# A change to a kernel

A Trainium2 kernel in raw Bass. Each change is traced through the code before it is run; then its result is given, and at the end why.

## The inputs

From the reference program:

~~~python
D_MODEL = 2048
BATCH = 1
SEQ = 256
DEPTH = 1
POOL_WIDTH = D_MODEL // 2
POOL_WINDOWS = (2, 4, 8, 16)
N_POOL_GROUPS = len(POOL_WINDOWS)
POOL_GROUP = POOL_WIDTH // N_POOL_GROUPS
N_Q_HEADS = 16
N_KV_HEADS = 4
GROUP = N_Q_HEADS // N_KV_HEADS
HEAD_DIM = D_MODEL // N_Q_HEADS
NSA_WIDTH = N_Q_HEADS * HEAD_DIM
KV_WIDTH = N_KV_HEADS * HEAD_DIM
CMP_BLOCK = 32
CMP_STRIDE = 16
CMP_HIDDEN = 2 * HEAD_DIM
SEL_BLOCK = 64
N_SEL = 16
WINDOW = 512
Q_BLOCK = 128
ROPE_THETA = 10000.0
EPS = 1e-6
NEG = -1e30
FORCE = 1e6
N_BRANCHES = 2
IN_SPLITS = (POOL_WIDTH, POOL_WIDTH, NSA_WIDTH, KV_WIDTH, KV_WIDTH, KV_WIDTH, KV_WIDTH,
             KV_WIDTH, KV_WIDTH, NSA_WIDTH, 3 * N_Q_HEADS)
D_IN = sum(IN_SPLITS)
FOX_HEADS = 8
FOX_HEAD_DIM = 128
FOX_WIDTH = FOX_HEADS * FOX_HEAD_DIM
ATTN_BLOCK = 128
MLSTM_HEADS = 4
MLSTM_QK_DIM = 128
MLSTM_V_DIM = 256
MLSTM_QK_WIDTH = MLSTM_HEADS * MLSTM_QK_DIM
MLSTM_V_WIDTH = MLSTM_HEADS * MLSTM_V_DIM
MLSTM_CONV = 4
def setup_inputs(seed=0):
    out = dict(first_inputs(seed))
    for name, value in second_inputs(seed + 1).items():
        if name != "x":
            out[name + "_2"] = value
    return out
def setup_inputs(seed=0):
    import zlib
    import numpy as np
    out = dict(_drawn_inputs(seed))
    spreads = {}
    factors = {'cmp_pe_k': 8.0,
     'cmp_pe_v': 3.001,
     'b_merge': 22.689,
     'mlstm_conv_b_2': 6.068,
     'mlstm_i_bias_2': 64.0,
     'fox_out_norm_w_2': 9.419,
     'mlstm_out_norm_w_2': 9.397,
     'norm2_w_2': 9.888,
     'final_norm_w_2': 7.703}
    for name, (base, spread) in spreads.items():
        noise = np.random.default_rng([zlib.crc32(name.encode()), seed]).standard_normal(out[name].shape)
        drawn = base * np.exp(spread * noise) if base else spread * noise
        out[name] = __import__('jax').numpy.asarray(drawn.astype(out[name].dtype))
    for name, factor in factors.items():
        out[name] = (out[name] * factor).astype(out[name].dtype)
    return out
~~~

## The kernel

This version passes the check below. Parts that the changes do not touch are left out, as marked.

~~~python
from contextlib import ExitStack
import numpy as np
import concourse.bass as bass
from concourse import mybir
ALU = mybir.AluOpType
ACT = mybir.ActivationFunctionType
AX = mybir.AxisListType
F32 = mybir.dt.float32
F32R = mybir.dt.float32r
U32 = mybir.dt.uint32
P = 128
T = 256
TB = T // P
D = 2048
KC = D // P
# ... lines 16 to 18 left out
RING = 4
# ... lines 20 to 22 left out
NG = len(WINDOWS)
# ... lines 24 to 30 left out
PH, NK, TOPK = 8, 128, 16
HK = PH * TOPK
# ... lines 33 to 37 left out
HALF = NK // 2
CHOOSE_G, MAKE_G, LATE_G = 7, 9, 4
# ... lines 40 to 52 left out
    at = sum(GATE_COUNT[0:slot - EARLY])
    return range(at, at + GATE_COUNT[slot - EARLY])
assert len(GATE_COUNT) == HALF - EARLY and sum(GATE_COUNT) == 64
TRACK = 8
# ... lines 57 to 65 left out
FIRST_PARAMS = 128 + KC
# ... lines 67 to 69 left out
CELL_AT = ((1, 1, 4, 4), (2, 3, 5, 6))
CONV_UNIT = 5
PARAMS = [("ident", 128), ("norm1", KC), ("mask", 256), ("cos", 256), ("sin", 256), ("ccos", NC4), ("csin", NC4),
# ... lines 73 to 79 stand in the diff
    at, out = 0, {}
    for name, width in table:
        out[name] = (at, width)
# ... lines 83 to 85 left out
    at, out = 0, {}
# ... lines 87 to 91 left out
    at, out = 0, {}
# ... lines 93 to 109 left out
    at, out = [1] * 4, {}
    for name, n in PHASES:
        out[name] = tuple(at)
        at = [a + f for a, f in zip(at, fills_per_bank(name, n))]
    return out
def build_two_blocks(nc, x, stream, cmpw, params, stage1, mixw_in, fnw1, fnw, gates_dram, out):
# ... lines 116 to 120 left out
    with ExitStack() as ctx:
        def sb(name, shape, dt=F32):
            return ctx.enter_context(nc.sbuf_tensor(name, shape, dt))
        def sem(name):
            return ctx.enter_context(nc.semaphore(name))
        bank = [ctx.enter_context(nc.psum_tensor(f"bank{b}", [P, 512], F32)) for b in range(8)]
# ... lines 127 to 132 left out
        ghi = sb("ghi", [P, 2, T], F32R)
        glo = sb("glo", [P, 2, T], F32R)
# ... lines 135 to 138 left out
        token_scale = sb("token_scale", [P, T])
        ones = sb("ones", [P, P])
        def prm(name, a=0, b=None):
            o, w = PO[name]
            return par[:, o + a:o + (w if b is None else b)]
# ... lines 144 to 146 left out
        def region(a, n):
            return R[:, a:a + n]
# ... lines 149 to 208 left out
        sc_at = HALF * T
        scores = region(sc_at, 4096).rearrange("p (u n) -> p u n", n=NK)
        cand = region(sc_at, 4096).rearrange("p (b h c) -> p b h c", b=TB, h=PH)
        onehots = region(sc_at, 4096).rearrange("p (b h k j) -> p b h k j", b=TB, h=PH, k=TOPK)
        topv = region(sc_at + 4096, 512).rearrange("p (u k) -> p u k", k=TOPK)
        topi = region(sc_at + 4608, 512).bitcast(U32).rearrange("p (u k) -> p u k", k=TOPK)
        topf = region(sc_at + 5120, 512).rearrange("p (u k) -> p u k", k=TOPK)
        finv = region(sc_at + 5632, 256).rearrange("p (b h k) -> p b h k", b=TB, h=PH)
        fini = region(sc_at + 5888, 256).bitcast(U32).rearrange("p (b h k) -> p b h k", b=TB, h=PH)
        fab_u = region(sc_at + 6144, 512).bitcast(U32).rearrange("p (s b c) -> p s b c", s=2, b=TB)
# ... lines 219 to 230 stand in the diff
        roots = st[:, 260:264]
        scales = st[:, 264:268]
        one = st[:, 300:302]
        rstd2, half_rstd2 = st[:, 268:270], st[:, 270:272]
        both_weights = st[:, 272:288]
        act_in = [region(HALF * T + 7936, 2 * T), region(HALF * T, 2 * T)]
# ... lines 237 to 251 left out
        junk = [prm("cos"), prm("sin")]
        zs = st[:, 208:224].rearrange("p (b h) -> p b h", b=TB)
        rowst = st[0:8, 224:232]
        slot_full = [sem(f"slot_full{s}") for s in range(2)]
        raw_free = [sem(f"raw_free{s}") for s in range(2)]
        hi_ready = [sem(f"hi_ready{s}") for s in range(2)]
# ... lines 258 to 264 stand in the diff
        params_in, stage1_in, fnw_in, out_done = (sem(n) for n in (
            "params_in", "stage1_in", "fnw_in", "out_done"))
        x_block, few_params, one_set, x1_weighted, x2_back = [sem("x_block0"), sem("x_block1")], sem("few_params"), sem("one_set"), \
            sem("x1_weighted"), sem("x2_back")
        gelu_done, rstd3_ready, acts_scaled = sem("gelu_done"), sem("rstd3_ready"), sem("acts_scaled")
        weights_ready, diagonal_ready, scale_turned, scale_ready, rstd2_ready = (
            sem(n) for n in ("weights_ready", "diagonal_ready", "scale_turned", "scale_ready", "rstd2_ready"))
        sq_done, ms_ready, rt_done, xn_ready, turned = (sem(n) for n in (
            "sq_done", "ms_ready", "rt_done", "xn_ready", "turned"))
        (gbr_copied, gbr_turned, gates_ready, pooled, z_ready, y_pool, silu_done, swapped, roped, kb_ready, hid_copied, hid_turned,
         hid_silu, kc_ready, kc_copied, kc_roped, vc_ready, vc_copied) = (sem(n) for n in (
             "gbr_copied", "gbr_turned", "gates_ready", "pooled", "z_ready", "y_pool", "silu_done", "swapped", "roped",
             "kb_ready", "hid_copied", "hid_turned", "hid_silu", "kc_ready", "kc_copied", "kc_roped", "vc_ready", "vc_copied"))
        vc_zeroed = sem("vc_zeroed")
        cw_high, cw_split, kb_summed, kb_high = (sem(n) for n in ("cw_high", "cw_split", "kb_summed", "kb_high"))
        (scores_ready, scores_read, max_ready, exp_done, probs_ready, probsT_ready, probsT_copied, o_done,
         o_read) = (sem(n) for n in (
             "scores_ready", "scores_read", "max_ready", "exp_done", "probs_ready", "probsT_ready",
             "probsT_copied", "o_done", "o_read"))
        halved, tanh_done, branch_weighed = sem("halved"), sem("tanh_done"), sem("branch_weighed")
        merged_ready, x1_ready, x2_ready, fnw1_in = (sem(n) for n in (
            "merged_ready", "x1_ready", "x2_ready", "fnw1_in"))
        branch_high, branch_split = sem("branch_high"), sem("branch_split")
        y_high, y_split = sem("y_high"), sem("y_split")
        (row_e, row_l, row_y, rows_ready, nat_ready, nat_copied, a_ready,
         conv_done, conv_silu, q_ready, knat_ready, knat_copied, av_ready, C_ready, C_copied) = (sem(n) for n in (
# ... lines 291 to 293 left out
        (f_scores, f_read, f_max, f_exp, f_T, f_copied, f_o, f_oread) = (sem(n) for n in (
            "f_scores", "f_read", "f_max", "f_exp", "f_T", "f_copied", "f_o", "f_oread"))
        (m_scores, m_max, m_exp, m_sm, m_T, m_copied, m_num, m_read) = (sem(n) for n in (
            "m_scores", "m_max", "m_exp", "m_sm", "m_T", "m_copied", "m_num", "m_read"))
        mo_sig, cells, head_sq, head_ms, head_rt = (sem(n) for n in (
            "mo_sig", "cells", "head_sq", "head_ms", "head_rt"))
        (qs_ready, qs_copied, gate_arg, gate_exp, chosen_ready, chosenT, chosenT_copied) = (
            sem(n) for n in ("qs_ready", "qs_copied", "gate_arg", "gate_exp", "chosen_ready",
                             "chosenT", "chosenT_copied"))
        hot_ready, hot_used = sem("hot_ready"), sem("hot_used")
        g_kept, g_weighted = sem("g_kept"), sem("g_weighted")
        gated = [sem("gated0"), sem("gated1")]
        acts_high, acts_split = ([sem(f"{n}{s}") for s in range(2)] for n in ("acts_high", "acts_split"))
        x3_ready, x3_bank, rstd_ready = (sem(n) for n in ("x3_ready", "x3_bank", "rstd_ready"))
        x3_weighted = [sem("x3_weighted0"), sem("x3_weighted1")]
        result = [sem("result0"), sem("result1")]
        dve_step, act_step, pool_step = sem("dve_step"), sem("act_step"), sem("pool_step")
        def stepper(eng, s):
            n = [0]
            def step(ins):
                n[0] += 1
                ins.then_inc(s, 1)
                eng.wait_ge(s, n[0])
# ... lines 317 to 333 left out
        def gate_block(j, n):
            return G[:, :, bass.ds(j, n), :]
# ... lines 336 to 360 left out
        def _(pe):
            mm = nc.tensor.matmul
# ... lines 363 to 427 left out
            def row_slot(to, s, t, low_parts, beside=False):
                for n, (x_, w) in enumerate(((hTh, whi), (hTl, whi), (hTh, wlo))):
                    if n == 2:
                        low_parts()
                    for kk in range(4):
# ... lines 433 to 435 left out
                        src = (ghi, glo, ghi)[n] if beside and kk < 2 else x_
# ... lines 437 to 480 left out
            for s_ in (*bank_free, *gated, *slot_used):
                pe.sem_inc(s_, 1)
# ... lines 483 to 778 left out
            keysT = prm("keysT").rearrange("p (s n) -> p s n", s=2)
# ... lines 780 to 796 left out
            def turn_chosen():
                for b in range(TB):
                    pe.wait_ge(chosen_ready, b + 1)
                    for s in range(3):
                        last = nc.tensor.transpose(bank[4 + b][:, s * P:(s + 1) * P], chosen[:, b, s, :], ident)
                    last.then_inc(chosenT, 1)
            for s in range(RING):
                t_slot("peer_u0", 0, s, lambda k: key_scores(2 * PH - 2 + s) if s < 2 and k == KC // 2 else None)
            phase_t("peer_u0", 1, CHOOSE_G - 1)
            for s in range(RING):
                t_slot("peer_u0", CHOOSE_G - 1, s, lambda k: turn_chosen() if s == RING - 1 and k == KC // 2 else None)
            pe.wait_ge(chosenT_copied, 1)
            pe.sem_inc(hot_used, 2)
            def token_gates(groups, k):
                every = KC // (4 * len(groups))
                if k % every == every - 1:
                    n, c = divmod(k // every, 4)
                    m = groups[n]
                    if c == 0:
                        pe.wait_ge(g_kept, m + 1)
# ... lines 817 to 823 stand in the diff
            for slot in range(EARLY, HALF):
                groups = groups_of(slot)
                t_slot("peer_u0", *divmod(slot, RING), (lambda k: token_gates(groups, k)) if groups else None)
            def expert_values(half, i, first, last_group, slots=RING):
                name = f"peer_v{half}"
                for s in range(slots):
                    t = s % 2
                    pe.wait_ge(hi_ready[t], rounded(name, i, s))
                    pe.wait_ge(acts_split[t], acts(half, i, s))
                    pe.wait_ge(raw_free[t], consumed(name, i, s))
                    for b in ((1, 0) if first and s == 0 else (0, 1)):
# ... lines 835 to 838 left out
                        for n, (x_, w) in enumerate(((ghi, whi), (ghi, wlo), (glo, whi))):
                            for c in range(4):
                                last = mm(bank[4 * b + c][:], x_[:, t, ts_], w[t][:, c * 512:(c + 1) * 512],
# ... lines 842 to 844 left out
            def last_values(name, i):
                pe.wait_ge(raw_free[1], consumed(name, i, 3))
                pe.wait_ge(acts_split[1], acts(1, i, 3))
# ... lines 848 to 853 left out
            for half in range(2):
# ... lines 855 to 862 left out
                else:
                    pe.wait_ge(g_kept, 4 + T // 4)
# ... lines 865 to 876 left out
        def _(act):
            step = stepper(act, act_step)
            A = nc.scalar.activation
            def split(name, i, s):
# ... lines 881 to 884 left out
                A(whi[t][:, 0:w], raw[t][:, 0:w], ACT.Copy).then_inc(hi_ready[t], 1)
# ... lines 886 to 911 left out
            def phase_n(name, dst, between=None, started=False, ahead=None, scale=1.0):
                def evac(g):
                    act.wait_ge(slot_used[1], multiplied(name, g, 3))
                    A(dst[:, g, 0, :], bank[2 * (g % 2)][:], ACT.Copy, scale=scale).then_inc(bank_free[2 * (g % 2)], 1)
# ... lines 916 to 943 left out
            def hidden_high(n):
                act.wait_ge(cw_full[n % 2], 16 * (n // 2 + 1))
                A(cw_hi[n % 2][:], cw[n % 2], ACT.Copy).then_inc(cw_high, 1)
            def key_high(v, a):
                act.wait_ge(kb_summed, 2 * v + a + 1)
                A(kb[v][:, a * CS:(a + 1) * CS, 0, :], kb_sum[a], ACT.Copy).then_inc(kb_high, 1)
# ... lines 950 to 968 left out
            A(gbr_rows, bank[5][0:48, 0:T], ACT.Copy).then_inc(gbr_copied, 1)
            for b in range(4):
                act.wait_ge(bank_free[b], B0["in_n"][b])
            def swap_halves(j):
# ... lines 973 to 975 left out
                src = pT[:, KS0 + 2 * j:KS0 + 2 * j + 2, :]
                A(buf[0:64], src[64:128], ACT.Copy)
                A(buf[64:128], src[0:64], ACT.Copy).then_inc(swapped, 1)
            def copy_hidden(v):
                act.wait_ge(cw_used[1], RING * (v + 1))
                A(hid_rows[v], bank[6 + v][0:2 * NC4, 0:CH], ACT.Copy).then_inc(hid_copied, 1)
# ... lines 982 to 990 left out
            for n in range(4 * RING):
# ... lines 992 to 1008 left out
                if n == 6:
# ... lines 1010 to 1012 left out
                    A(kcS[64:128], bank[4][0:64, 0:NC4], ACT.Copy).then_inc(kc_copied, 1)
# ... lines 1014 to 1017 left out
                if n == 14:
                    act.wait_ge(vc_ready, 1)
                    act.wait_ge(vc_zeroed, 1)
                    A(vcs[0:NCMP, :], bank[5][0:NCMP, :], ACT.Copy).then_inc(vc_copied, 1)
# ... lines 1022 to 1032 left out
            def nsa_copy(u):
# ... lines 1034 to 1038 left out
                A(PcT[0:NCMP, a, :], bank[4 + a][0:NCMP, 0:P], ACT.Copy).then_inc(probsT_copied, 1)
# ... lines 1040 to 1080 left out
            for j in range(4):
                A(y_hi[:, 2 * j:2 * j + 2, :], pT[:, U0 + 2 * j:U0 + 2 * j + 2, :], ACT.Copy).then_inc(y_high, 1)
            def branch_high_part(j):
                A(hTh[:, 2 * j:2 * j + 2, :], pT[:, GN0 + 2 * j:GN0 + 2 * j + 2, :], ACT.Copy).then_inc(branch_high, 1)
# ... lines 1085 to 1094 left out
            def first_high(i, s):
                if s == 3:
                    act.wait_ge(merged_ready, 1)
                    A(ghi[:], gate0[:, 0:2, :], ACT.Copy).then_inc(branch_high, 1)
            def merged_high(j):
                act.wait_ge(merged_ready, j + 1)
                A(hTh[:, 2 * j:2 * j + 2, :], gate0[:, 2 * j:2 * j + 2, :], ACT.Copy).then_inc(branch_high, 1)
# ... lines 1102 to 1109 left out
            def square_part(v, b, g):
# ... lines 1111 to 1114 left out
                src = (xres[:, b] if v == 0 else scr_of[1][:, b * D:(b + 1) * D])[:, g * 512:(g + 1) * 512]
                A(squared[:, 8 * v + 4 * b + g, :], src, ACT.Square, accum_out=half_sq[:, v, b, g:g + 1]).then_inc(sq_done, 1)
# ... lines 1117 to 1142 left out
            for n in range(1, 4 * RING):
                if n + 1 < 4 * RING:
                    split("in2_t", *divmod(n + 1, RING))
                else:
# ... lines 1147 to 1152 stand in the diff
            def gate_rows(g, s):
                if g == 0 and s == 3:
                    act.wait_ge(row_y, 1)
# ... lines 1156 to 1167 left out
            def mix_evac(n):
                if n < len(MIX):
                    name, i, s = MIX[n]
                    if name == "in2_n" and s == 3:
                        act.wait_ge(slot_used[1], multiplied(name, i, 3))
                        if i < 2:
                            A(vN2[:, 2 + i, 0, :], bank[0][:], ACT.Copy, scale=rstd2[:, 0:1]).then_inc(bank_free[0], 1)
# ... lines 1175 to 1182 left out
            A(natc[:, 0:36], bank[4][:, 0:36], ACT.Copy).then_inc(nat_copied, 1)
# ... lines 1184 to 1195 left out
            def fox_copy(u):
# ... lines 1197 to 1200 left out
                A(PT2[:, a, 0:n], bank[6 + a][:, 0:n], ACT.Copy).then_inc(f_copied, 1)
# ... lines 1202 to 1216 left out
            A(knat, bank[7][:].rearrange("p (h d) -> p h d", h=MH), ACT.Copy).then_inc(knat_copied, 1)
# ... lines 1218 to 1222 left out
            def m_copy(u):
# ... lines 1224 to 1227 left out
                A(SmT[:, a, :], bank[6 + a][:, 0:P], ACT.Copy).then_inc(m_copied, 1)
# ... lines 1229 to 1294 left out
            for n in range(1, 2 * PH):
# ... lines 1296 to 1303 left out
                if n == 2:
                    act.wait_ge(scale_turned, 2)
                    A(token_scale[:], bank[7][:, 0:T], ACT.Copy).then_inc(scale_ready, 1)
            def scaled_in(half, p):
                i, b = divmod(p, 2)
                if f"peer_u{half}" in SUMMED:
                    act.wait_ge(acts_scaled, HALF // 2 * (half if len(SUMMED) == 2 else 0) + p + 1)
# ... lines 1311 to 1313 left out
            def gelu_early(p):
                A(gate_block(2 * p, 2), scaled_in(0, p).rearrange("p (j g t) -> p g j t", j=2, t=4),
                  ACT.Gelu).then_inc(gelu_done, 1)
            for slot in range(EARLY):
                split("peer_u0", *divmod(slot + 1, RING))
                if slot < 2:
                    copy_scores(2 * PH - 2 + slot)
                if slot == EARLY - 1:
                    act.wait_ge(chosenT, TB)
                    for b in range(TB):
                        last = A(idxT[:, :, b * P:(b + 1) * P], bank[4 + b][:, 0:3 * P].rearrange("p (s t) -> p s t", s=3),
                                 ACT.Copy)
                    last.then_inc(chosenT_copied, 1)
                if slot in SCALED_AT:
                    gelu_early(SCALED_AT[slot])
                if slot in EXP_AT:
                    n = EXP_AT.index(slot)
# ... lines 1331 to 1347 stand in the diff
                act.wait_ge(gated[b], 1 + (p - FIRST_GATED) // 2)
                if made < T // 4:
                    A(G[:, made:, j:j + 2, :], view[:, made:], ACT.Gelu)
                A(gelu_u[:, b, :].rearrange("p (j g t) -> p g j t", j=2, t=4)[:, 0:made], view[:, 0:made],
                  ACT.Gelu).then_inc(gelu_done, 1)
            for slot in range(EARLY, HALF):
                if slot + 1 < HALF:
# ... lines 1355 to 1359 left out
                if slot in SCALED_AT and slot + 2 < HALF:
                    gelu_parts(SCALED_AT[slot], groups_of(slot).stop)
            def gelu_late(p):
                x_ = scaled_in(1, p)
                if p < 2 * LATE_G:
                    A(late_acts[:, 2 * p:2 * p + 2, :].rearrange("p j t -> p (j t)"), x_, ACT.Gelu).then_inc(gelu_done, 1)
                else:
                    act.wait_ge(gated[p % 2], gated_before(p))
# ... lines 1368 to 1379 stand in the diff
                    split("peer_u1", 0, 0)
                    for slot in range(HALF):
                        if slot + 1 < HALF:
                            split("peer_u1", *divmod(slot + 1, RING))
# ... lines 1384 to 1390 stand in the diff
                if half:
                    for b in range(2):
                        act.wait_ge(gated[b], gated_before(4 * LATE_G + b) + 1)
# ... lines 1394 to 1396 left out
                if half == 0:
                    gelu_parts(HALF // 2 - 2, T // 4)
                split(name, 0, 1)
                if half:
                    gelu_late(HALF // 2 - 1)
                else:
                    gelu_parts(HALF // 2 - 1, T // 4)
# ... lines 1404 to 1406 left out
                for b in range(2):
                    act.wait_ge(gated[b], gated_before(HALF // 2 + b if half else 2 * LATE_G + b))
                with act.Fori(1, G0[name][1]) as i:
                    for s in range(RING):
                        split(name, i, s)
# ... lines 1412 to 1419 stand in the diff
                act.wait_ge(x3_ready, j + 1)
                A(unused3[:, j, :], xres[:, b, c * 512:(c + 1) * 512], ACT.Square,
# ... lines 1422 to 1426 left out
            A(early, early, ACT.Copy, scale=rstd[:, 1:2]).then_inc(result[1], 1)
            act.wait_ge(x3_weighted[0], 4)
            for n in range(2):
                half = weighted[:, 0, n * 1024:(n + 1) * 1024]
                A(half, half, ACT.Copy, scale=rstd[:, 0:1]).then_inc(result[0], 1)
        @block.gpsimd
        def _(pool):
            step = stepper(pool, pool_step)
            bufs = pool_buf
# ... lines 1436 to 1441 stand in the diff
            pool.wait_ge(stage1_in, 16)
            for b in range(2):
                pool.wait_ge(bank_free[b], B0["in_u"][b] + 4)
            step(nc.gpsimd.memset(region(pool_at, 2 * W), 0.0))
            for c in range(2 * NG):
# ... lines 1447 to 1454 left out
                step(nc.gpsimd.tensor_scalar(bufs[1 - a][:, PAD:], bufs[a][:, PAD:], 1.0 / w, None, ALU.mult))
                step(nc.gpsimd.tensor_tensor(bufs[1 - a][:, PAD:PAD + 16], bufs[a][:, PAD:PAD + 16], inv[:, g, :],
# ... lines 1457 to 1462 stand in the diff
                pool.wait_ge(x3_ready, c + 1)
                nc.gpsimd.tensor_tensor(weighted[:, 0, cs], xres[:, 0, cs], raw[0][:, cs], ALU.mult).then_inc(x3_weighted[0], 1)
        @block.vector
        def _(dve):
# ... lines 1467 to 1472 left out
            def scaled(n, src, scale):
                for h in range(2):
                    for b in range(TB):
                        at = slice(h * 1024, (h + 1) * 1024)
                        V.tensor_scalar(scr_of[n][:, b * D:(b + 1) * D][:, at], src(b)[:, at], scale[:, b:b + 1], None,
# ... lines 1478 to 1486 left out
            def split(name, i, s):
# ... lines 1488 to 1490 left out
                V.tensor_tensor(wlo[t][:, 0:w], raw[t][:, 0:w], whi[t][:, 0:w].bitcast(F32),
                                ALU.subtract).then_inc(raw_free[t], 1)
# ... lines 1493 to 1550 left out
            def residual(g, ready, scale):
                gs = slice(g * 512, (g + 1) * 512)
                for b in range(TB):
                    step(V.scalar_tensor_tensor(out=xres[:, b, gs], in0=bank[2 * (g % 2) + b][:], scalar=scale, in1=xres[:, b, gs],
                                                op0=ALU.mult, op1=ALU.add))
                    dve.sem_inc(bank_free[2 * (g % 2) + b], 1)
                    dve.sem_inc(ready, 1)
# ... lines 1558 to 1566 left out
            V.tensor_scalar(prm("bmerge"), prm("bmerge"), 0.5, None, ALU.mult).then_inc(halved, 1)
            V.tensor_tensor(fold[0:2 * NC4, :], ident[0:2 * NC4, 0:NC4], ident[0:2 * NC4, NC4:2 * NC4], ALU.add)
            def key_sum(v, a):
                src, pe_name = ((KCR0, "pek"), (VCR0, "pev"))[v]
# ... lines 1571 to 1585 left out
            def hidden_low(n):
                dve.wait_ge(cw_high, n + 1)
                V.tensor_tensor(cw_lo[n % 2][:], cw[n % 2], cw_hi[n % 2][:].bitcast(F32), ALU.subtract).then_inc(cw_split, 1)
# ... lines 1589 to 1709 left out
            for j in range(4):
                at = slice(2 * j, 2 * j + 2)
                dve.wait_ge(y_high, j + 1)
                V.tensor_tensor(y_lo[:, at, :], pT[:, U0 + 2 * j:U0 + 2 * j + 2, :], y_hi[:, at, :].bitcast(F32),
                                ALU.subtract).then_inc(y_split, 1)
            def branch_low_part(n, j, src):
                at = slice(2 * j, 2 * j + 2)
                dve.wait_ge(branch_high, n + 1)
                V.tensor_tensor(hTl[:, at, :], src[:, at, :], hTh[:, at, :].bitcast(F32),
                                ALU.subtract).then_inc(branch_split, 1)
# ... lines 1720 to 1758 left out
            def last_branches(_, s):
# ... lines 1760 to 1763 left out
                if s == 3:
                    dve.wait_ge(branch_high, 9)
                    V.tensor_tensor(glo[:], gate0[:, 0:2, :], ghi[:].bitcast(F32), ALU.subtract).then_inc(branch_split, 1)
# ... lines 1767 to 1808 left out
            V.tensor_tensor(both_weights, prm("fnwk"), prm("norm2"), ALU.mult).then_inc(weights_ready, 1)
# ... lines 1810 to 1848 left out
            def convolve(j):
                src, y = pT[:, MQ0 + j, :], conv[:, j, :]
# ... lines 1851 to 1859 left out
            def gate_rows(g, s):
# ... lines 1861 to 1883 left out
                    V.tensor_tensor_scan(rows[0:8, 6, :], bc(prm_rows("cone", 8), [8, T]), rows[0:8, 0, :], 0.0,
                                         ALU.mult, ALU.add)
                    for c in range(TB):
                        cs = slice(c * P, (c + 1) * P)
                        last = V.tensor_tensor_scan(rows[0:4, 8, cs], bc(prm_rows("cone", 4), [4, P]),
                                                    rows[0:4, 2, cs], 0.0, ALU.mult, ALU.add)
# ... lines 1890 to 1897 left out
                elif (g, s) == (2, 2):
                    V.tensor_copy(rows[0:4, 10, 0:P], rows[0:4, 8, 0:P])
                    V.tensor_scalar(rows[0:4, 10, P:T], rows[0:4, 8, P:T], rowst[0:4, 2:3], None, ALU.add)
                    V.tensor_tensor(rowst[0:4, 1:2], bl, rowst[0:4, 2:3], ALU.subtract).then_inc(a_ready, 1)
# ... lines 1902 to 1907 left out
            def mix_evac(n):
                if n < len(MIX):
                    name, i, s = MIX[n]
                    if name == "in2_m" and s % 2 == 1:
                        b = s // 2
                        dve.wait_ge(slot_used[1], multiplied(name, i, s))
                        V.tensor_tensor(pT[:, MQ0 + 4 * i + 2 * b:MQ0 + 4 * i + 2 * b + 2, :],
                                        bank[b][:].rearrange("p (j t) -> p j t", t=T),
                                        bc(token_scale[:].unsqueeze(1), [P, 2, T]), ALU.mult).then_inc(bank_free[b], 1)
# ... lines 1917 to 1968 left out
            def m_mask(u):
# ... lines 1970 to 1979 left out
                V.tensor_tensor(mst[:, a, 2:3], g_col, mst[:, a, 0:1], ALU.subtract).then_inc(m_max, 1)
# ... lines 1981 to 2097 left out
            dve.sem_inc(rstd3_ready, 1)
# ... lines 2099 to 2113 left out
            def sum_acts(half, n):
                if f"peer_u{half}" in SUMMED:
                    i, s = divmod(n, RING)
                    dve.wait_ge(slot_used[s % 2], multiplied(f"peer_u{half}", i, s))
                    if n % 2 == 0:
                        dve.wait_ge(gelu_done, HALF // 2 * half + n // 2 + 1)
# ... lines 2120 to 2123 left out
            def scale_acts(half, p):
                i, b = divmod(p, 2)
                if f"peer_u{half}" in SUMMED:
                    pair = act_in[half].rearrange("p (j t) -> p j t", t=T)
                    V.tensor_tensor(pair, pair, bc(token_scale[:].unsqueeze(1), [P, 2, T]), ALU.mult).then_inc(acts_scaled, 1)
                    return
                dve.wait_ge(slot_used[1], multiplied(f"peer_u{half}", i, 2 * b + 1))
                dve.wait_ge(gelu_done, HALF // 2 * half + p + 1)
                V.tensor_tensor(act_in[half].rearrange("p (j t) -> p j t", t=T), bank[b][:].rearrange("p (j t) -> p j t", t=T),
                                bc(token_scale[:].unsqueeze(1), [P, 2, T]), ALU.mult).then_inc(bank_free[b], 1)
            def choose(b, n):
# ... lines 2135 to 2143 left out
                elif n == 6:
# ... lines 2145 to 2151 left out
                    V.tensor_tensor(finv[:, b], finv[:, b], bc(zs[:, b, :].unsqueeze(2), [P, PH, TOPK]),
                                    ALU.subtract).then_inc(gate_arg, 1)
                elif part == 0:
                    step(V.tensor_tensor(onehots[:, b], bc(fab[:, side, b].unsqueeze(3), [P, PH, TOPK, TOPK]),
                                         bc(prm("iota", 0, TOPK).unsqueeze(1).unsqueeze(1), [P, PH, TOPK, TOPK]),
                                         ALU.is_equal))
                elif part == 1:
                    tf4 = topf[:, 16 * b:16 * b + 16].rearrange("p (h s) k -> p h s k", s=2)
                    step(V.tensor_tensor(onehots[:, b], onehots[:, b],
                                         bc(tf4[:, :, side, :].unsqueeze(2), [P, PH, TOPK, TOPK]), ALU.mult))
                else:
                    step(V.tensor_reduce(chosen[:, b, side, :].rearrange("p (h k) -> p h k", h=PH), onehots[:, b],
                                         AX.X, ALU.add))
                if n == 12:
                    dve.wait_ge(gate_exp, b + 1)
                    step(V.tensor_reduce(zs[:, b, :], finv[:, b], AX.X, ALU.add))
# ... lines 2168 to 2173 stand in the diff
            for n in range(1, 2 * PH):
                if n + 1 < 2 * PH:
                    split("wq", *divmod(n + 1, RING))
# ... lines 2177 to 2181 left out
            evac_one("wq", *divmod(2 * PH - 1, RING))
            dve.sem_inc(gelu_done, 1)
# ... lines 2184 to 2191 left out
            for hp in range(KEYS_BESIDE, 2 * PH):
# ... lines 2193 to 2203 left out
            def hot_rows(m):
                dve.wait_ge(hot_used, m + 1)
                at = 4 * m % TRACK
                V.tensor_tensor(second_hot[:, at:at + 4, :], bc(prm("iota").unsqueeze(1), [P, 4, NK]),
                                bc(idxT[:, 1, 4 * m:4 * m + 4].unsqueeze(2), [P, 4, NK]), ALU.is_equal)
# ... lines 2209 to 2221 stand in the diff
            for m in range(2):
                hot_rows(m)
            dve.wait_ge(gelu_done, FIRST_GATED + 1)
            def gate_made(p, made):
                j, b = 2 * p, p % 2
                dve.wait_ge(gelu_done, p + 2)
                dve.wait_ge(g_kept, 4 + made)
                gb = G[:, 0:made, j:j + 2, :]
                V.tensor_tensor(gb, gb, gelu_u[:, b, :].rearrange("p (j g t) -> p g j t", j=2, t=4)[:, 0:made],
                                ALU.mult).then_inc(gated[b], 1)
            for slot in range(EARLY, HALF):
# ... lines 2233 to 2235 left out
                if slot + 1 < HALF:
# ... lines 2237 to 2241 left out
                    if m + 2 < T // 4:
                        hot_rows(m + 2)
                if slot in SCALED_AT and slot + 2 < HALF:
# ... lines 2245 to 2259 stand in the diff
                for c in range(8):
                    xs = xres[:, c // 4, (c % 4) * 512:(c % 4 + 1) * 512]
                    V.tensor_tensor(xs, bank[c][:], xs, ALU.add).then_inc(ready, 1)
# ... lines 2263 to 2268 stand in the diff
            for half in range(2):
                if half == 0:
                    dve.wait_ge(g_weighted, 4 + T // 4)
                else:
                    split("peer_u1", 0, 0)
                    add_experts(0, v_read)
                    for slot in range(HALF):
# ... lines 2276 to 2279 left out
                        if slot + 1 < HALF:
# ... lines 2281 to 2283 left out
                        if RING * LATE_G <= slot < 2 * RING * LATE_G:
                            gate_late(slot - RING * LATE_G)
                        if SCALED_AT.get(slot, 0) >= 2 * LATE_G:
# ... lines 2287 to 2330 left out
def on_partitions(v):
    return v.reshape(-1, P).T
def layout(i):
# ... lines 2334 to 2337 left out
    u, gp, q, kcr, vcr, ks, vs, kw, vw, gn, gb = part
# ... lines 2339 to 2350 left out
    for at, c in zip(ROW_AT, (ff, mi, mf)):
# ... lines 2352 to 2364 left out
    def rot(pos):
        ang = (pos.astype(f)[None, :] * inv[:, None]).astype(f)
        c, s = np.cos(ang), np.sin(ang)
        return np.concatenate([c, c]).astype(f), np.concatenate([-s, s]).astype(f)
    cos, sin = rot(t)
    ccos, csin = (np.tile(a, (1, HKV)) for a in rot(np.arange(NCMP) * CS + CB - 1))
    tri = np.where(np.arange(P)[None, :] <= np.arange(P)[:, None], 0, NEG)
    valid = (np.arange(NCMP) * CS + CB - 1)[None, :] <= t[:, None]
    per_block = lambda a: a.reshape(TB, P, NCMP).transpose(1, 0, 2).reshape(P, TB * NCMP)
    table = {
        "ident": np.eye(P), "mask": np.concatenate([np.zeros((P, P)), tri], 1), "cos": cos, "sin": sin,
        "ccos": ccos, "csin": csin, "cmask": per_block(np.where(valid | ~valid.any(1, keepdims=True), 0, NEG)), "cvalid": per_block(valid),
        "iota": np.tile(np.arange(P), (P, 1)), "cone": np.ones((P, 1)),
        "norm1": on_partitions(i["norm_w"][0]), "norm2": on_partitions(i["norm1_w_2"][0]),
        "norm3": on_partitions(i["norm2_w_2"][0]), "fnwk": on_partitions(i["final_norm_w"]),
        "mixnorm": on_partitions(np.concatenate([i["fox_out_norm_w_2"][0], i["mlstm_out_norm_w_2"][0]])),
        "pscale": on_partitions(i["pool_scale"][0]), "bmerge": on_partitions(i["b_merge"][0]),
        "pek": i["cmp_pe_k"][0].T, "pev": i["cmp_pe_v"][0].T,
        "convw": i["mlstm_conv_w_2"][0].reshape(4, 8, P).transpose(2, 1, 0).reshape(P, 32),
        "convb": on_partitions(i["mlstm_conv_b_2"][0]),
# ... lines 2385 to 2390 stand in the diff
        "invcnt": np.tile((f(1) / cnt[:, :16]).reshape(1, NG * 16), (P, 1)),
        "w2k": i["cmp_w2_k"][0].reshape(2, P, DH).transpose(1, 0, 2).reshape(P, 2 * DH),
        "w2v": i["cmp_w2_v"][0].reshape(2, P, DH).transpose(1, 0, 2).reshape(P, 2 * DH),
    }
    def packed(names, values):
        off, n = offsets(names)
        a = np.zeros((P, n), f)
# ... lines 2398 to 2402 left out
    return {"x": i["x"], "stream": stream, "cmpw": np.concatenate([cmp_w1(i["cmp_w1_k"]), cmp_w1(i["cmp_w1_v"])]),
            "params": packed(PARAMS, table), "stage1": packed(STAGE1, table1),
            "mixw": i["pool_mix"][0].reshape(NG, 2, P, 256).transpose(2, 0, 1, 3).reshape(P, 2048), "fnw1": i["final_norm_w"], "fnw": i["final_norm_w_2"]}
def kernel(**inputs):
    import concourse.bacc as bacc
    from concourse.bass_utils import run_bass_kernel_spmd
    arrays = {n: np.ascontiguousarray(a) for n, a in layout({k: np.asarray(v) for k, v in inputs.items()}).items()}
# ... lines 2410 to 2416 stand in the diff
~~~

## The check

Each version is built for the chip and then run in the instruction-level simulator with its race detector on. The run must end, and the outputs must be finite and agree with the reference within bounds. A version can fail by a data race, a semaphore race, a deadlock, NaN or inf, wrong values, a read of memory that it has not written, or a refusal by the build. The simulator fills memory that was never written with NaN and refuses most reads of bytes that still belong to an earlier tile.

## Change 1, to the kernel above

~~~diff
--- before.py
+++ after.py
@@ -73,7 +73,7 @@
           ("cmask", TB * NCMP), ("cvalid", TB * NCMP), ("iota", 128),
           ("norm2", KC), ("norm3", KC), ("mixnorm", KC), ("pscale", 8), ("bmerge", 32),
           ("pek", CB), ("pev", CB), ("convw", 32), ("convb", 8), ("fbias", 1), ("ibias", 1), ("mfbias", 1),
-          ("keysT", 2 * NK), ("cone", 1), ("fnwk", KC)]
+          ("keysT", 2 * NK), ("cone", 1), ("fnwk", KC), ("tokens", 8)]
 STAGE1 = [("invcnt", NG * 16), ("w2k", 2 * DH), ("w2v", 2 * DH)]
 R_WORDS = 25088
 def offsets(table):
@@ -219,12 +219,15 @@
         fab = region(sc_at + 6656, 512).rearrange("p (s b h k) -> p s b h k", s=2, b=TB, h=PH)
         chosen = region(sc_at + 7168, 768).rearrange("p (b s c) -> p b s c", b=TB, s=3)
         idxT = region(sc_at, 768).rearrange("p (s t) -> p s t", s=3)
-        first_hot = region(sc_at + 768, TRACK * NK).rearrange("p (t n) -> p t n", n=NK)
+        first_hot = region(sc_at + 768, TRACK * HALF).rearrange("p (t n) -> p t n", n=HALF)
         second_hot = region(sc_at + 1792, TRACK * NK).rearrange("p (t n) -> p t n", n=NK)
-        staged = region(sc_at + 2816, 512).rearrange("p (a k) -> p a k", a=2)
+        cell_f = region(sc_at + 8448, TB * HK).rearrange("p (b c) -> p b c", b=TB)
+        cell_u = region(sc_at + 8448, TB * HK).bitcast(U32).rearrange("p (b c) -> p b c", b=TB)
+        gates_rows = gates_dram.rearrange("(j p t) o -> j p (t o)", p=P, t=T)
         late_acts = region(sc_at + 4608, RING * LATE_G * T).rearrange("p (j t) -> p j t", t=T)
         gelu_u = region(sc_at + 3328, 1024).rearrange("p (a k) -> p a k", a=2)
         G = region(0, HALF * T).rearrange("p (g j t) -> p g j t", g=T // 4, t=4)
+        G1 = region(0, HALF * T).rearrange("p (j t) -> p j t", t=T)
         squared = region(0, 8192).rearrange("p (n c) -> p n c", c=512)
         half_sq = st[:, 240:256].rearrange("p (v b g) -> p v b g", v=2, b=TB)
         sums2 = st[:, 256:260]
@@ -258,7 +261,8 @@
         slot_used = [sem(f"slot_used{s}") for s in range(2)]
         hTh_part, hTl_part = sem("hTh_part"), sem("hTl_part")
         mixw_loaded, gates_in, v_read = sem("mixw_loaded"), sem("gates_in"), sem("v_read")
-        staged_out = [sem("staged_out0"), sem("staged_out1")]
+        zero_rows, cells_known, scattered = (sem(n) for n in ("zero_rows", "cells_known", "scattered"))
+        zeroed = [sem("zeroed0"), sem("zeroed1")]
         bank_free = [sem(f"bank_free{b}") for b in range(4)]
         cw_full = [sem("cw_full0"), sem("cw_full1")]
         cw_used = [sem("cw_used0"), sem("cw_used1")]
@@ -817,7 +821,7 @@
                         pe.wait_ge(g_weighted, m + 1)
                         pe.wait_ge(hot_ready, m + 1)
                     at = (4 * m + c) % TRACK
-                    last = mm(bank[4 + m % 4][:, c * P:(c + 1) * P], second_hot[:, at, :], first_hot[:, at, :],
+                    last = mm(bank[4 + m % 4][:, c * HALF:(c + 1) * HALF], second_hot[:, at, :], first_hot[:, at, :],
                               start=True, stop=True)
                     if c == 3:
                         last.then_inc(hot_used, 1)
@@ -1147,6 +1151,8 @@
                     split("narrow2", 0, 0)
                 if n == 2:
                     act.wait_ge(scale_turned, 1)
+                    for q in range(2):
+                        act.wait_ge(zeroed[q], 16 * (NK // 2))
                     A(token_scale[:], bank[4][:, 0:T], ACT.Copy).then_inc(scale_ready, 1)
             split("narrow2", 0, 1)
             split("in2_v", 0, 0)
@@ -1331,17 +1337,10 @@
                     act.wait_ge(gate_arg, n + 1)
                     A(finv[:, n], finv[:, n], ACT.Exp).then_inc(gate_exp, 1)
             act.sem_inc(g_kept, 4)
-            for q in range(2):
-                act.sem_inc(staged_out[q], 16)
             def keep_gates(m, known):
-                src = bank[4 + m % 4][:].rearrange("p (t n) -> p n t", t=4)
+                src = bank[4 + m % 4][:, 0:4 * HALF].rearrange("p (t n) -> p n t", t=4)
                 act.wait_ge(g_weighted, m + 5)
-                A(G[:, m, known:, :], src[:, known:HALF, :], ACT.Copy)
-                act.wait_ge(staged_out[m % 2], 16 * (m // 2 + 1))
-                A(staged[:, m % 2, :].rearrange("p (j t) -> p j t", t=4), src[:, HALF:NK, :],
-                  ACT.Copy).then_inc(g_kept, 1)
-                act.wait_ge(g_kept, m + 5)
-                act.dma_start(gates_dram[m], staged[:, m % 2, :]).then_inc(staged_out[m % 2], 16)
+                A(G[:, m, known:, :], src[:, known:HALF, :], ACT.Copy).then_inc(g_kept, 1)
             def gelu_parts(p, made):
                 j, b = 2 * p, p % 2
                 view = scaled_in(0, p).rearrange("p (j g t) -> p g j t", j=2, t=4)
@@ -1368,12 +1367,15 @@
                     A(gelu_u[:, p % 2, :], x_, ACT.Gelu).then_inc(gelu_done, 1)
             def high_acts(half, i, s):
                 t = s % 2
+                if half:
+                    A(ghi[:, t:t + 1, :], G1[:, bass.ds(i * 4 + s, 1), :], ACT.Copy).then_inc(acts_high[t], 1)
+                    return
                 A(ghi[:, t, :].rearrange("p (g o t) -> p g o t", o=1, t=4), gate_block(i * 4 + s, 1),
                   ACT.Copy).then_inc(acts_high[t], 1)
-            def load_gates(i, s):
-                n = T // 4 // (RING * LATE_G)
-                act.dma_start(G[:, bass.ds(i * (RING * n) + s * n, n), :, :].rearrange("p g j t -> p g (j t)"),
-                              gates_dram[bass.ds(i * (RING * n) + s * n, n)].rearrange("g p c -> p g c")
+            def load_gates(n):
+                if n == 0:
+                    act.wait_ge(scattered, 16 * TB * HK)
+                act.dma_start(G1[:, 4 * n:4 * n + 4, :], gates_rows[HALF + 4 * n:HALF + 4 * n + 4].rearrange("j p t -> p j t")
                               ).then_inc(gates_in, 16)
             for half in range(2):
                 if half:
@@ -1384,7 +1386,7 @@
                         else:
                             split("peer_v1", 0, 0)
                         if slot < RING * LATE_G:
-                            load_gates(*divmod(slot, RING))
+                            load_gates(slot)
                         if slot in SCALED_AT:
                             gelu_late(SCALED_AT[slot])
                 name = f"peer_v{half}"
@@ -1412,8 +1414,6 @@
                         high_acts(half, i, s)
                 if half == 0:
                     act.wait_ge(raw_free[1], consumed(name, G0[name][1] - 1, 3))
-                    for q in range(2):
-                        act.wait_ge(staged_out[q], 16 + 16 * (T // 8))
             A(rt, msq, ACT.Sqrt)
             for j in range(8):
                 b, c = divmod(j, 4)
@@ -1436,6 +1436,7 @@
             inv = s1("invcnt").rearrange("p (g t) -> p g t", g=NG)
             nc.gpsimd.memset(ones[:], 1.0)
             nc.gpsimd.memset(st[:, 300:304], 1.0).then_inc(one_set, 1)
+            nc.gpsimd.memset(token_scale[:], 0.0).then_inc(zero_rows, 1)
             pool.wait_ge(cw_used[1], 2 * RING)
             nc.gpsimd.memset(vcs, 0.0)
             nc.gpsimd.memset(PcT, 0.0).then_inc(vc_zeroed, 1)
@@ -1457,6 +1458,22 @@
                                              ALU.mult))
                 nc.gpsimd.tensor_tensor(u, bufs[1 - a][:, PAD:], u, ALU.subtract).then_inc(pooled, 1)
                 pool.wait_ge(pooled, c + 1)
+            pool.wait_ge(zero_rows, 1)
+            for j in range(NK):
+                if j >= 2:
+                    pool.wait_ge(zeroed[j % 2], 16 * (j // 2))
+                pool.dma_start(gates_rows[j], token_scale[:]).then_inc(zeroed[j % 2], 16)
+            for q in range(2):
+                pool.wait_ge(zeroed[q], 16 * (NK // 2))
+            for b in range(TB):
+                pool.wait_ge(chosen_ready, b + 1)
+                pool.wait_ge(cells_known, b + 1)
+                for h in range(PH):
+                    for c in range(h * TOPK, (h + 1) * TOPK):
+                        nc.gpsimd.indirect_dma_start(
+                            gates_dram, bass.IndirectOffsetOnAxis(ap=cell_u[:, b, c:c + 1], axis=0),
+                            chosen[:, b, 2, c:c + 1], None, compute_op=ALU.add).then_inc(scattered, 16)
+                    pool.wait_ge(scattered, 16 * (b * HK + (h + 1) * TOPK))
             pool.wait_ge(fnw_in, 16)
             for c in range(4):
                 cs = slice(c * 512, (c + 1) * 512)
@@ -2168,6 +2185,10 @@
                     step(V.reciprocal(zs[:, b, :], zs[:, b, :]))
                     V.tensor_tensor(chosen[:, b, 2, :].rearrange("p (h k) -> p h k", h=PH), finv[:, b],
                                     bc(zs[:, b, :].unsqueeze(2), [P, PH, TOPK]), ALU.mult).then_inc(chosen_ready, 1)
+                    step(V.scalar_tensor_tensor(out=cell_f[:, b, :], in0=chosen[:, b, 0, :], scalar=float(P), in1=chosen[:, b, 1, :],
+                                                op0=ALU.mult, op1=ALU.add))
+                    V.tensor_scalar(cell_u[:, b, :], cell_f[:, b, :], float(T), prm("tokens", b, b + 1),
+                                    ALU.mult, ALU.add).then_inc(cells_known, 1)
             def key_rows(hp):
                 dve.wait_ge(qs_copied, hp + 1)
                 step(top16([(scores[:, v, :], topv[:, v, :], topi[:, v, :]) for v in (hp, 2 * PH + hp)], step))
@@ -2209,13 +2230,13 @@
                 for t in range(4):
                     def col(s):
                         return idxT[:, s, 4 * m + t:4 * m + t + 1]
-                    last = V.tensor_scalar(first_hot[:, at + t, :], prm("iota"), col(0), col(2),
+                    last = V.tensor_scalar(first_hot[:, at + t, :], prm("iota", 0, HALF), col(0), col(2),
                                            ALU.is_equal, ALU.mult)
                 last.then_inc(hot_ready, 1)
             def weigh(m, known):
                 dve.wait_ge(hot_used, m + 3)
                 g4 = G[:, m, 0:known, :]
-                V.tensor_tensor(g4, bank[4 + m % 4][:].rearrange("p (t n) -> p n t", t=4)[:, 0:known, :],
+                V.tensor_tensor(g4, bank[4 + m % 4][:, 0:4 * HALF].rearrange("p (t n) -> p n t", t=4)[:, 0:known, :],
                                 g4, ALU.mult).then_inc(g_weighted, 1)
             dve.sem_inc(g_weighted, 4)
             dve.wait_ge(chosenT_copied, 1)
@@ -2245,15 +2266,13 @@
                     gate_made(SCALED_AT[slot], groups_of(slot).stop)
             def gate_pair(p):
                 dve.wait_ge(gelu_done, HALF // 2 + p + 2)
-                gb = gate_block(2 * p, 2)
-                V.tensor_tensor(gb, gb, gelu_u[:, p % 2, :].rearrange("p (j g t) -> p g j t", j=2, t=4),
-                                ALU.mult).then_inc(gated[p % 2], 1)
+                gb = G1[:, 2 * p:2 * p + 2, :]
+                V.tensor_tensor(gb, gb, gelu_u[:, p % 2, :].rearrange("p (j t) -> p j t", t=T), ALU.mult).then_inc(gated[p % 2], 1)
             def gate_late(j):
                 if j == 0:
                     dve.wait_ge(gates_in, 16 * RING * LATE_G)
                     dve.wait_ge(gelu_done, HALF // 2 + 2 * LATE_G + 1)
-                gb = gate_block(j, 1)
-                V.tensor_tensor(gb, gb, late_acts[:, j:j + 1, :].rearrange("p j (g t) -> p g j t", t=4), ALU.mult)
+                V.tensor_tensor(G1[:, j, :], G1[:, j, :], late_acts[:, j, :], ALU.mult)
             def add_experts(half, ready):
                 name = f"peer_v{half}"
                 dve.wait_ge(slot_used[1], multiplied(name, G0[name][1] - 1, 3))
@@ -2263,6 +2282,10 @@
             def low_acts(half, i, s):
                 t = s % 2
                 dve.wait_ge(acts_high[t], acts(half, i, s))
+                if half:
+                    V.tensor_tensor(glo[:, t:t + 1, :], G1[:, bass.ds(i * 4 + s, 1), :], ghi[:, t:t + 1, :].bitcast(F32),
+                                    ALU.subtract).then_inc(acts_split[t], 1)
+                    return
                 V.tensor_tensor(glo[:, t, :].rearrange("p (g o t) -> p g o t", o=1, t=4), gate_block(i * 4 + s, 1),
                                 ghi[:, t, :].bitcast(F32).rearrange("p (g o t) -> p g o t", o=1, t=4),
                                 ALU.subtract).then_inc(acts_split[t], 1)
@@ -2385,6 +2408,7 @@
         "fbias": i["fox_f_bias_2"][0][:, None], "ibias": i["mlstm_i_bias_2"][0][:, None],
         "mfbias": i["mlstm_f_bias_2"][0][:, None],
         "keysT": i["peer_keys_2"][0].transpose(2, 0, 1).reshape(P, 2 * NK),
+        "tokens": on_partitions(np.arange(8 * P)),
     }
     cnt = np.minimum(t[None, :] + 1, np.array(WINDOWS)[:, None]).astype(f)
     table1 = {
@@ -2410,7 +2434,7 @@
     nc = bacc.Bacc("TRN2", target_bir_lowering=False, num_devices=1)
     args = [nc.dram_tensor(n, a.shape, F32, kind="ExternalInput").ap() for n, a in arrays.items()]
     out = nc.dram_tensor("out", (1, T, D), F32, kind="ExternalOutput").ap()
-    gates_dram = nc.dram_tensor("gates_dram", (T // 4, P, HALF * 4), F32, kind="Internal").ap()
+    gates_dram = nc.dram_tensor("gates_dram", (NK * P * T, 1), F32, kind="Internal").ap()
     build_two_blocks(nc, *args, gates_dram, out)
     r = run_bass_kernel_spmd(nc, [arrays], core_ids=[0])
     return r.results[0]["out"]
~~~

### Trace

1. Hunks in order.
 - PARAMS gains `("tokens", 8)`.
 - `first_hot` narrows to HALF columns. `staged` goes. `cell_f`/`cell_u` appear at sc_at+8448, with `gates_rows` and `G1`.
 - Semaphores `staged_out` go. `zero_rows`, `cells_known`, `scattered` and `zeroed[2]` come.
 - PE gate matmul: 64 columns per token in bank 4+m%4.
 - ACT waits for `zeroed` before writing `token_scale`.
 - `keep_gates` loses its staging and DMA.
 - `high_acts` and `load_gates` use `G1` in half 1. The end-of-half-0 `staged_out` waits go.
 - Pool zeroes `token_scale`, writes zeros to `gates_dram`, then scatters.
 - DVE makes the cells. Narrower hot rows and `weigh`. `gate_pair`, `gate_late`, `low_acts` use `G1`.
 - Host adds the `tokens` table; `gates_dram` becomes (NK*P*T, 1).

2. Space in R. HALF*T = 16384, so `cell_f` starts at 16384+8448 = 24832 and is 2*128 = 256 words long. It ends at 25088, which is `R_WORDS`, so it fits exactly. `par` grows by 32 bytes per partition. The total cannot be formed, and the growth is small.

3. Aliases of the cells. `chosen` spans sc_at+7168..7936, `act_in[0]` 7936..8448, cells 8448..8704. `late_acts` spans 4608..8704, over both `chosen` and the cells. Can `gelu_late` overwrite bytes a scatter still reads? ACT runs `load_gates(slot)` before `gelu_late(SCALED_AT[slot])` in each slot. At slot 0 it executes `act.wait_ge(scattered, 16 * TB * HK)`, 16*2*128 = 4096. Pool issues 2*8*16 = 256 scatters of 16 each, 4096. ACT cannot reach a `late_acts` write before every scatter has landed. In half 0, `idxT` (0..768), `first_hot` (768..1280), `second_hot` (1792..2816) and `gelu_u` (3328..4352) miss both ranges. Other users of these words lie in left-out lines 149 to 208.

4. Cell arithmetic. At n == 12 both sides of `chosen` are written by stepped reductions, since each `part` branch uses `step`. `cell_f` is j*128 + p, also stepped. The next instruction multiplies by 256 and adds `prm("tokens", b, b + 1)`, reading fp32 and writing U32 over the same bytes element by element. `on_partitions(np.arange(1024))` puts b*128 + partition in column b, the token. The largest index is 127*32768 + 127*256 + 255 = 4194303, below 2^24, so exact in fp32, and the last row of `gates_dram`. The pointer scalar is [P, 1]; the operands are in SBUF. Legal.

5. Layout. The matmul puts the second index on partitions and the first in columns, so G is [second, first]. `gates_rows` is j, p, t with j first and p second, matching the cell formula. For n = 0 the load moves j 64..67 into `G1[:, 0:4]`; n = 7 moves 92..95; n = 15 moves 124..127 into 60..63. All 64 blocks are filled, each load [128, 4, 256] on both sides.

6. Zeroing. Pool's memset of `token_scale` increments `zero_rows`, and Pool waits on it before the DMAs. For j = 2 it waits `zeroed[0]` >= 16; for j = 64, >= 512; for j = 127, `zeroed[1]` >= 1008. One DMA is in flight per semaphore, so each count is unambiguous. Both totals reach 1024 = 16*64 before any scatter. Does ACT overwrite the zero source early? Its first printed write of `token_scale` stands after waits for 1024 on both. Pool's zeroing depends only on first-block work (`pooled`), earlier than `in2_t` on ACT, so no printed cycle arises.

7. Scatters. Each moves 128 values, one per token, so no index repeats inside one DMA. Sixteen share `scattered` in flight: for one token they are the 16 chosen pairs of one head, distinct candidates barring exact ties. Different heads may name one cell, and the Trainium skill's DMA page says an accumulate whose bytes another access touches can lose a write unless the earlier semaphore is awaited. Pool waits `16 * (b * HK + (h + 1) * TOPK)` after each head: 256 after the first, 2304 after b = 1, h = 0, 4096 at the end. Each equals everything issued so far, so a partial count from another DMA cannot satisfy it. Accumulation is issued from GpSimd, as the same page demands. If the race detector treated an indirect destination as the whole tensor, the sixteen would conflict; no printed line settles that, and the real addresses are disjoint.

8. Sources of the scatter. `chosen[:, b, 2]` increments `chosen_ready` and `cell_u` increments `cells_known`; Pool waits for b + 1 on both. Written before read.

9. Gates of half 0. `first_hot` compares `iota` 0..63 with the first index, so an index of 64 or more gives zeros. Four matmuls fill columns 0..255 of the bank. Each uses start=True and clears the others' bits, but nothing accumulates afterwards. `weigh` and `keep_gates` read only columns 0:256. ACT waits `g_weighted` m + 5 before its copy, keeping DVE and ACT apart on the bank. `g_kept` rises once per m, now on the copy itself; PE's wait m + 1 with the initial 4 keeps four banks of lead. The removed `g_kept` wait on ACT guarded only the removed DMA.

10. Loads over G. Does the DMA of half 1 overwrite G before half 0's readers finish? The retained `act.wait_ge(raw_free[1], consumed(...))` precedes it. Whether DVE's last `low_acts` stands ahead of that increment is in left-out lines. The old first load wrote groups 0..3 across all j, including the last block read, so the needed order for early loads is not stricter now; the removed `staged_out` waits counted only ACT's own stores and ordered no DVE read. The wait on `scattered` only delays the load.

11. Half 1 consumers. `gate_late(0)` waits `gates_in` 256 = 16 loads * 16 at slot 16, before the other late blocks. `gate_pair` handles p >= 8, hence blocks 16 and up, with `gelu_u` as (j t), the order ACT writes from `scaled_in`. `late_acts` is likewise j, t. `high_acts` and `low_acts` use block i*4+s with [P, 1, 256] on every operand. The `gated` waits still count pairs, since `gate_pair` still increments once each.

12. Deadlock and limits. Pool's later work is only the waits on `fnw_in` and `x3_ready` and the multiplies that raise `x3_weighted`; its waits on `chosen_ready` and `cells_known` are met by DVE without Pool's scatters. ACT's wait on `scattered` needs only these. The semaphore count rises by three, and the printed declarations come to about 150 of the 256 on the core, of which some are reserved.

13. Weighing. No fault follows from the printed lines. The riskiest access is the in-flight accumulation into `gates_dram`, closed by the wait on `scattered` after each head and by the distinct pairs within a head. Next is `late_acts` over the cells, closed by ACT's wait for 4096. What remains is the detector's view of indirect writes and the unseen region users. The forecast is a pass.

Verdict before the run: it passes the check (chance of passing: 70 in 100).

### Result

The version passed the check. It also gave the right result on a Trainium2 chip.

## Why change 1 passed

A near version failed with a semaphore race:

~~~text
SemaphoreRace: Pool (I-14361) waits for semaphore $113 zeroed >= 16, which can be met by Pool (I-14358) (incremented it to 16) and also by Pool (I-14359) (incremented it to 32): on hardware the wait may pass after either.
~~~

From that version to this one:

~~~diff
--- before.py
+++ after.py
@@ -262,5 +262,6 @@
         hTh_part, hTl_part = sem("hTh_part"), sem("hTl_part")
         mixw_loaded, gates_in, v_read = sem("mixw_loaded"), sem("gates_in"), sem("v_read")
-        zeroed, zero_rows, cells_known, scattered = (sem(n) for n in ("zeroed", "zero_rows", "cells_known", "scattered"))
+        zero_rows, cells_known, scattered = (sem(n) for n in ("zero_rows", "cells_known", "scattered"))
+        zeroed = [sem("zeroed0"), sem("zeroed1")]
         bank_free = [sem(f"bank_free{b}") for b in range(4)]
         cw_full = [sem("cw_full0"), sem("cw_full1")]
@@ -1151,5 +1152,6 @@
                 if n == 2:
                     act.wait_ge(scale_turned, 1)
-                    act.wait_ge(zeroed, 16 * NK)
+                    for q in range(2):
+                        act.wait_ge(zeroed[q], 16 * (NK // 2))
                     A(token_scale[:], bank[4][:, 0:T], ACT.Copy).then_inc(scale_ready, 1)
             split("narrow2", 0, 1)
@@ -1460,7 +1462,8 @@
             for j in range(NK):
                 if j >= 2:
-                    pool.wait_ge(zeroed, 16 * (j - 1))
-                pool.dma_start(gates_rows[j], token_scale[:]).then_inc(zeroed, 16)
-            pool.wait_ge(zeroed, 16 * NK)
+                    pool.wait_ge(zeroed[j % 2], 16 * (j // 2))
+                pool.dma_start(gates_rows[j], token_scale[:]).then_inc(zeroed[j % 2], 16)
+            for q in range(2):
+                pool.wait_ge(zeroed[q], 16 * (NK // 2))
             for b in range(TB):
                 pool.wait_ge(chosen_ready, b + 1)
~~~

The easiest break was the zeroing loop, where Pool keeps two DMAs in flight. Each semaphore serves only alternate rows: `pool.wait_ge(zeroed[j % 2], 16 * (j // 2))` runs before the next DMA on that semaphore. At j = 2 only row 0 can bring `zeroed[0]` to 16; at j = 127, 63 earlier odd rows give exactly 1008. The closing waits ask for 16*64 = 1024 on each.

The near version used one `zeroed`. At j = 2 it waited for 16 with rows 0 and 1 both outstanding. The message names that: Pool's wait >= 16 can be met by I-14358 and also by I-14359. These are likely the DMAs of rows 0 and 1. The deciding rule is in the message, and the Trainium skill's DMA page agrees: one semaphore per in-flight slot, because engine completions mix. Harm on a chip from the near version is not run; those waits only throttle, and its last wait, 16*128 = 2048, covers every row.

The scatters share `scattered` sixteen at a time, yet `16 * (b * HK + (h + 1) * TOPK)` equals everything issued, so no partial set meets it. It also separates heads, whose cells may coincide.

The trace in hindsight. The forecast was right. Step 6 decided it: it placed one DMA in flight per semaphore and recounted 16, 512, 1008 and 1024, which is exactly what the near version lacked. Step 7 closed the scatters with 256, 2304 and 4096. Step 13 named the scatters as the riskiest access and did not list the zeroing waits, where the near version in fact failed.

The pass settles step 7's doubt about the detector's view of indirect writes for this run; the chip's right result agrees on values. Step 10 rests on left-out lines for the last `low_acts`, step 3 on lines 149 to 208 for other users of the region, and step 7 on the absence of exact ties, which no printed line guarantees.

To carry over. When a loop keeps several DMAs in flight, check each wait against the increments on that semaphore that it does not count: each must be ordered after the wait or after the increments that the wait counts. Two ways to get this are to give each in-flight slot its own semaphore, or to wait for the total of everything issued.
